# A change to a kernel

A Trainium2 kernel in Tile. Each change is traced through the code before it is run; then its result is given, and at the end why.

## The inputs

From the reference program:

~~~python
D_MODEL = 1024
BATCH = 1
SEQ = 512
DEPTH = 2
CHUNK = 64
N_MIXERS = 2
N_CONV_LAYERS = (DEPTH + 1) // 2
N_SSD_LAYERS = DEPTH // 2
N_MOD = 6
EPS = 1e-6
SC_WIDTH = 3
M_EXPAND = 2
M_D_INNER = M_EXPAND * D_MODEL
M_HEAD_DIM = 64
M_N_HEADS = M_D_INNER // M_HEAD_DIM
M_N_GROUPS = 8
M_HEADS_PER_GROUP = M_N_HEADS // M_N_GROUPS
M_D_STATE = 128
M_CONV_WIDTH = 4
M_CONV_DIM = M_D_INNER + 2 * M_N_GROUPS * M_D_STATE
M_IN_DIM = M_D_INNER + M_CONV_DIM + M_N_HEADS
SSD_CHUNK = CHUNK
D_FF = -(-8 * D_MODEL // (3 * 256)) * 256
DEPTH_2 = 1
HEAD_DIM = 64
A_HEADS = 8
A_KV_HEADS = 2
A_WINDOW = 128
B_HEADS = 8
B_KV_GROUPS = 2
CMP_BLOCK = 32
CMP_STRIDE = 16
CMP_HIDDEN = 256
SLC_BLOCK = 64
SLC_TOPK = 16
NSA_WINDOW = 512
NUM_BUCKETS = 32
MAX_DISTANCE = 128
D_FF_2 = 2816
CONV_WIDTH = 3
Q_BLOCK = 128
NEG = -1e30
BIG = 1e30
A_Q_DIM = A_HEADS * HEAD_DIM
A_KV_DIM = A_KV_HEADS * HEAD_DIM
B_Q_DIM = B_HEADS * HEAD_DIM
B_KV_DIM = B_KV_GROUPS * HEAD_DIM
def setup_inputs(seed=0):
    out = dict(first_inputs(seed))
    for name, value in second_inputs(seed + 1).items():
        if name != "x":
            out[name + "_2"] = value
    return out
def setup_inputs(seed=0):
    import zlib
    import numpy as np
    out = dict(_drawn_inputs(seed))
    spreads = {}
    factors = {'m_conv_b': 7.031,
     'm_d': 3.149,
     'm_norm_g': 8.0,
     'norm_mix_2': 8.0,
     'attn_sinks_2': 64.0,
     'cmp_pos_k_2': 8.0,
     'cmp_pos_v_2': 11.042,
     'norm_ffn_2': 4.268,
     'conv_b_2': 8.0}
    for name, (base, spread) in spreads.items():
        noise = np.random.default_rng([zlib.crc32(name.encode()), seed]).standard_normal(out[name].shape)
        drawn = base * np.exp(spread * noise) if base else spread * noise
        out[name] = __import__('jax').numpy.asarray(drawn.astype(out[name].dtype))
    for name, factor in factors.items():
        out[name] = (out[name] * factor).astype(out[name].dtype)
    return out
~~~

## The kernel

This version passes the check below. Parts that the changes do not touch are left out, as marked.

~~~python
import math
from contextlib import ExitStack
import numpy as np
import concourse.bass as bass
import concourse.tile as tile
from concourse import mybir
from concourse._compat import with_exitstack
from concourse.masks import make_identity
import concourse._compat as _compat
def _warn_once_fixed(msg, *args, **kwargs):
    pass
_compat.warn_once_per_call_stack = _warn_once_fixed
_compat.log.warn_once_per_call_stack = _warn_once_fixed
try:
    import concourse.bass as _b
    _b.log.warn_once_per_call_stack = _warn_once_fixed
except Exception:
    pass
F32 = mybir.dt.float32
F32R = mybir.dt.float32r
BF16 = mybir.dt.bfloat16
AF = mybir.ActivationFunctionType
OP = mybir.AluOpType
PSUM = bass.MemoryType.PSUM
EPS = 1e-6
D = 1024
T = 512
FF = 2816
KD = 8
KF = 22
def dram(ap, off, pat):
    return bass.AP(tensor=ap.tensor, offset=ap.offset + off, ap=pat)
class WeightStream:
    def __init__(self, nc, pool, raw_bufs, split_bufs):
        self.nc, self.pool = nc, pool
        self.rb, self.sb = raw_bufs, split_bufs
        self.items, self.subs = [], []
        self.loaded = self.split = self.used = 0
    def add(self, loads, shape, subs):
        self.items.append({"loads": loads, "shape": shape, "raw": None})
        for s in subs:
            self.subs.append((len(self.items) - 1, s))
    def add_in(self, w, cols, kd=KD, group=128):
        n = sum(c for _, c in cols)
        row = w.shape[-1]
        loads, o = [], 0
        for c0, c in cols:
            loads.append(((slice(None), slice(o, o + c)), dram(w, c0, [[row, 128], [128 * row, kd], [1, c]])))
            o += c
        subs = [(slice(None), slice(j, min(j + group, n))) for j in range(0, n, group)]
        self.add(loads, [kd, n], subs)
    def add_out(self, w, half, k0, nk):
        row = w.shape[-1]
        src = dram(w, k0 * 128 * row + half * 512, [[row, 128], [128 * row, nk], [1, 512]])
        subs = [(slice(j, min(j + 2, nk)), slice(None)) for j in range(0, nk, 2)]
        self.add([((slice(None), slice(None)), src)], [nk, 512], subs)
    def _load(self, upto):
        while self.loaded < min(upto + 1, len(self.items)):
            it = self.items[self.loaded]
            a, b = it["shape"]
            raw = self.pool.tile([128, 2048], F32, name="wraw", bufs=self.rb)
            it["raw"] = raw[:, :a * b].rearrange("p (a b) -> p a b", b=b)
            for (sa, sb), src in it["loads"]:
                self.nc.sync.dma_start(it["raw"][:, sa, sb], src)
            self.loaded += 1
    def _split(self, upto):
        while self.split < min(upto + 1, len(self.subs)):
            i, s = self.subs[self.split]
            self._load(i)
            raw = self.items[i]["raw"][:, s[0], s[1]]
            a, b = raw.shape[1], raw.shape[2]
            h = self.pool.tile([128, 1024], F32R, name="wh", bufs=self.sb)
            l = self.pool.tile([128, 1024], F32R, name="wl", bufs=self.sb)
            h = h[:, :a * b].rearrange("p (a b) -> p a b", b=b)
            l = l[:, :a * b].rearrange("p (a b) -> p a b", b=b)
            self.nc.scalar.activation(h, raw, AF.Copy)
            self.nc.vector.tensor_tensor(l, raw, h.bitcast(F32), OP.subtract)
            self.subs[self.split] = (i, (h, l))
            last = self.split + 1 == len(self.subs) or self.subs[self.split + 1][0] != i
            self.split += 1
            if last:
                self._load(i + self.rb)
    def prefetch(self, n):
        self._split(self.used + n - 1)
    def get(self, ahead=None):
        k = self.used
        self.used += 1
        self._split(k + (self.sb - 1 if ahead is None else ahead))
        return self.subs[k][1]
@with_exitstack
def kernel_body(ctx: ExitStack, tc: tile.TileContext, I, out, stop=None):
    nc = tc.nc
    pe, act, dve, pool, sync = nc.tensor, nc.scalar, nc.vector, nc.gpsimd, nc.sync
    const = ctx.enter_context(tc.tile_pool(name="const", bufs=1))
    wpool = ctx.enter_context(tc.tile_pool(name="wpool", bufs=3))
    keep = ctx.enter_context(tc.tile_pool(name="keep", bufs=1))
    phase = {}
    dpool = ctx.enter_context(tc.tile_pool(name="dpool", bufs=1, space=bass.MemoryType.DRAM))
    ctx.enter_context(tc.manual_schedule())
    ws = WeightStream(nc, wpool, 2, 4)
    def ps(name="ps"):
        return phase["psum"][1].tile([128, 512], F32, name=name, bufs=phase["banks"][name])
    def open_pool(key, name, **kw):
        st = ExitStack()
        phase[key] = (st, st.enter_context(tc.tile_pool(name=name, bufs=1, **kw)))
    def open_psum(name, **banks):
        if "psum" in phase:
            close_pool("psum")
        phase["banks"] = banks
        open_pool("psum", name, space=PSUM)
    def close_pool(key):
        phase.pop(key)[0].close()
    def work(shape, name, bufs=1, dt=F32):
        return phase["work"][1].tile(shape, dt, name=name, bufs=bufs)
    def hidden():
        return phase["hid"][1].tile([128, T], F32, name="hid", bufs=phase["nhid"])
    def tmp(name="t512", bufs=None, n=512, dt=F32):
        return work([128, n], name, bufs or phase.get("ntmp", 4), dt)
    def col(name="c1", bufs=8, n=1):
        return keep.tile([128, n], F32, name=name, bufs=bufs)
    open_psum("psum0", ps=5, py=2, pf=1)
    ident = const.tile([128, 128], F32, name="ident")
    make_identity(nc, ident)
    ones = const.tile([128, 128], F32, name="ones")
    nc.gpsimd.memset(ones, 1.0)
    def plan():
        def outw(w, nk):
            for half in range(2):
                for k in range(0, nk, 4):
                    ws.add_out(w, half, k, min(4, nk - k))
# ... lines 131 to 149 left out
        def cmp_w1(w, i):
            ws.add([((slice(None), slice(None)), dram(w, i * 512 * 256, [[256, 128], [128 * 256, 4], [1, 256]]))],
                   [4, 256], [(slice(None), slice(None))])
# ... lines 153 to 176 left out
    def columns(src, rows, name, where=const):
        dst = where.tile([128, rows], F32, name=name)
        parts = []
        for r0 in range(0, rows, 128):
            n = min(128, rows - r0)
            t = work([128, 128], "tcol", 9)
            pool.dma_start(t[:n], dram(src, r0 * 128, [[128, n], [1, 128]]))
            parts.append((r0, n, t))
        def rest():
            for r0, n, t in parts:
                p = ps()
                pe.transpose(p[:, :n], t[:n], ident[:n, :n])
                dve.tensor_copy(dst[:, r0:r0 + n], p[:, :n])
        return dst, rest
    open_pool("ada", "ada")
    open_pool("work", "w0")
    c_col = const.tile([128, 8], F32, name="c_col")
    t8 = work([8, 128], "t8")
    sync.dma_start(t8, dram(I["c"], 0, [[128, 8], [1, 128]]))
    p0 = ps()
    pe.transpose(p0[:, :8], t8, ident[:8, :8])
    act.activation(c_col, p0[:, :8], AF.Silu)
    mod = dpool.tile([24, 512], F32, name="mod")
    ada_ps = {}
    def ada_tile(shape, name, bufs):
        return phase["ada" if "ada" in phase else "work"][1].tile(shape, F32, name=name, bufs=bufs)
    def ada_load(n, s, bufs, queue):
        t = ada_tile([128, 2048], "big", bufs)
        queue.dma_start(t.rearrange("p (k c) -> p k c", k=2),
                        dram(I["ada_w"], 2 * s * 128 * 12288 + n * D, [[12288, 128], [128 * 12288, 2], [1, D]]))
        return t
    ada_in = {}
    def ada_begin(n):
        i, s, k = n // 6, (n // 3) % 2, n % 3
        b, g = ada_tile([128, 512], "yg", 4)[:64], None
        dve.memset(b, 0.0)
        for q in range(2):
            sync.dma_start(b[32 * q:32 * q + 1, :], dram(I["ada_b"], n * D + q * 512, [[512, 1], [1, 512]]))
        if k == 1:
            dve.tensor_scalar(b, b, 1.0, None, op0=OP.add)
        if k:
            g = ada_tile([128, 512], "yg", 4)[:64]
            dve.memset(g, 1.0)
            for q in range(2):
                sync.dma_start(g[32 * q:32 * q + 1, :], dram(I["norm_g"], (4 * i + 2 * s + k - 1) * D + q * 512, [[512, 1], [1, 512]]))
        ada_in[n] = b, g
    def ada_step(n, s, raw, tag="py"):
        if s == 0:
            ada_ps[n] = ps(tag)
            for q in range(2):
                pe.matmul(ada_ps[n][32 * q:32 * q + 32, :], ones[32 * q:32 * q + 1, :32], ada_in[n][0][32 * q:32 * q + 1, :],
                          start=True, stop=False, tile_position=(32 * q, 32 * q))
        for k in range(2):
            for q in range(2):
                z = 32 * (2 * k + q)
                pe.matmul(ada_ps[n][z:z + 32, :], c_col[:, 2 * s + k:2 * s + k + 1].to_broadcast([128, 32]),
                          raw[:, D * k + 512 * q:D * k + 512 * q + 512], start=(s == 0 and k == 1), stop=(s == 3),
                          tile_position=(0, z))
    def ada_end(n):
        g, p = ada_in.pop(n)[1], ada_ps.pop(n)
        o = ada_tile([128, 512], "yg", 4)[:64]
        act.activation(o, p[64:], AF.Copy)
        dve.tensor_tensor(o, o, p[:64], OP.add)
        if g is not None:
            dve.tensor_tensor(o, o, g, OP.mult)
        for q in range(2):
            sync.dma_start(mod[2 * n + q:2 * n + q + 1, :], o[32 * q:32 * q + 1, :])
        return o
    class Ada:
        def __init__(self, rows, bufs):
            self.todo = [(n, s) for n in rows for s in range(4)]
            self.bufs, self.ready = bufs, []
            ada_begin(rows[0])
            for _ in range(bufs):
                self.load()
        def load(self):
            n = len(self.ready)
            if n < len(self.todo):
                self.ready.append(ada_load(*self.todo[n], self.bufs, pool))
        def step(self):
            if self.todo:
                n, s = self.todo.pop(0)
                ada_step(n, s, self.ready.pop(0))
                self.load()
                if s == 3:
                    ada_end(n)
                    if self.todo:
                        ada_begin(n + 1)
    def row(name, n):
        t = work([128, D], name)
        pool.dma_start(t, dram(mod[0:1, 0:1], n * D, [[0, 128], [1, D]]))
        return t
    def bcast(name, src, off, n=D):
        t = work([128, n], name)
        pool.dma_start(t, dram(src, off, [[0, 128], [1, n]]))
        return t
    x = []
    saved = dpool.tile([T, D], F32, name="saved")
    def open_x(name, src):
        open_pool("x", name, side="right")
        x[:] = [phase["x"][1].tile([128, D + 1], F32, name=f"x{b}") for b in range(4)]
        for b in range(4):
            pool.memset(x[b][:, D:], 32.0 * math.sqrt(EPS))
            sync.dma_start(x[b][:, :D], dram(src, b * 128 * D, [[D, 128], [1, D]]))
    open_pool("early", "early", side="right")
    early = phase["early"][1]
    mhalf = const.tile([128, 8], F32, name="mhalf")
    pool.memset(mhalf, -0.5)
    def rsqrt(v, n=1):
        y = col(f"r{n}", 4, n)
        pool.tensor_tensor(y, v, mhalf[:, :n], OP.pow)
        return y
    def mean_square(src, n, name="ms"):
        m = col(name, 6)
        junk = work([128, D + 1], "junk", 1, BF16)
        act.activation(junk[:, :n], src, AF.Square, scale=1.0 / 32.0, accum_out=m)
        return m
    class Split:
        def __init__(self):
            self.h = [keep.tile([128, 4, T], F32R, name=f"xh{i}") for i in range(2)]
            self.l = [keep.tile([128, 4, T], F32R, name=f"xl{i}") for i in range(2)]
            self.first = []
        def H(self, kt):
            return self.h[kt // 4][:, kt % 4, :]
        def L(self, kt):
            return self.l[kt // 4][:, kt % 4, :]
    hx = {}
    def hrow(b):
        if "hrow" not in phase or b % 2 == 0:
            phase["hrow"] = ada_tile([128, 2 * D], "big", phase["nbig"])
        return phase["hrow"][:, b % 2 * D:b % 2 * D + D]
    def scale_rows(b, A):
        h = hx[b] = hrow(b)
        if len(A) == 1:
            dve.tensor_tensor(h, x[b][:, :D], A[0], OP.mult)
        else:
            for i in range(2):
                sl = slice(512 * i, 512 * i + 512)
                dve.tensor_tensor(h[:, sl], x[b][:, sl], A[i], OP.mult)
    def diagonal(r):
        d = work([128, 128], "diag", 2)
        dve.tensor_scalar(d, ident, r, None, op0=OP.mult)
        return d
    def turn(b, diag, B, X, tag):
        h = hx.pop(b)
        r = []
        for i in range(2):
            p = ps(tag)
            for k in range(4):
                kt = 4 * i + k
                o = p[:, k * 128:(k + 1) * 128]
                if B is not None:
                    lhsT, rhs = B(kt)
                    pe.matmul(o, lhsT, rhs, start=True, stop=False)
                pe.matmul(o, h[:, kt * 128:(kt + 1) * 128], diag, start=(B is None), stop=True)
            p3 = p.rearrange("p (k t) -> p k t", k=4)
            act.activation(X.h[i][:, :, b * 128:(b + 1) * 128], p3, AF.Copy)
            r.append(p3)
        return r
    def low(b, r, X):
        sl = slice(b * 128, (b + 1) * 128)
        for i in range(2):
            dve.tensor_tensor(X.l[i][:, :, sl], r[i], X.h[i][:, :, sl].bitcast(F32), OP.subtract)
    def shift_rows(n):
        t = work([8, 128], "shift")
        pool.dma_start(t, dram(mod[0:1, 0:1], n * D, [[128, 8], [1, 128]]))
        return lambda kt: (t, ident[:8, kt:kt + 1].to_broadcast([8, 128]))
    def gemm_in(X, w, p, n=128, nk=KD, o=0):
        wh, wl = w
        for kt in range(nk):
            a, b = wh[:, kt, o:o + n], wl[:, kt, o:o + n]
            pe.matmul(p[:n], a, X.H(kt), start=(kt == 0), stop=False)
            pe.matmul(p[:n], a, X.L(kt), start=False, stop=False)
            pe.matmul(p[:n], b, X.H(kt), start=False, stop=(kt == nk - 1))
        return p
    def gemm_half(X, w, p, n, half):
        wh, wl = w
        s = slice(256 * half, 256 * half + 256)
        for kt in range(KD):
            a, b = wh[:, kt, :n], wl[:, kt, :n]
            pe.matmul(p[:n, s], a, X.H(kt)[:, s], start=(kt == 0), stop=False)
            pe.matmul(p[:n, s], a, X.L(kt)[:, s], start=False, stop=False)
            pe.matmul(p[:n, s], b, X.H(kt)[:, s], start=False, stop=(kt == KD - 1))
    class First:
        def __init__(self, X, ns):
            self.X, self.ns, self.w, self.p = X, ns, [], []
        def begin(self, upto):
            while len(self.w) < min(upto, len(self.ns)):
                i = len(self.w)
                self.w.append(ws.get(len(self.ns) - 1 - i))
                self.p.append(ps())
                gemm_half(self.X, self.w[i], self.p[i], self.ns[i], 0)
        def end(self):
            for i, n in enumerate(self.ns):
                gemm_half(self.X, self.w[i], self.p[i], n, 1)
                if i < len(self.ns) - 1:
                    ws.prefetch(i + 1)
            self.X.first = list(zip(self.p, self.ns))
    def gx(X, n=128, tag="ps"):
        if X.first:
            p, m = X.first.pop(0)
            assert m == n
            return p
        return gemm_in(X, ws.get(), ps(tag), n=n)
    TAIL = 4
    class OutHalf:
        def __init__(self, hid, nk, half, bufs=5):
            self.hid, self.nk, self.half, self.bufs = hid, nk, half, bufs
            self.banks = None
            self.tail = TAIL if half else 2
            self.parts, self.W, self.k = {}, {}, 0
        def split(self, k):
            if k < self.nk and k not in self.parts:
                h = work([128, T], "hh", self.bufs, F32R)
                l = work([128, T], "hl", self.bufs, F32R)
                act.activation(h, self.hid[k], AF.Copy)
                dve.tensor_tensor(l, self.hid[k], h.bitcast(F32), OP.subtract)
                self.parts[k] = (h, l)
        def mm(self, k, b):
            if self.banks is None:
                self.banks = [ps(t) for t in (("py", "py", "pf", "ps") if self.half else ("ps",) * 4)]
            h, l = self.parts[k]
            wh, wl = self.W[k]
            s = slice(b * 128, (b + 1) * 128)
            pe.matmul(self.banks[b], h[:, s], wh, start=(k == 0), stop=False)
            pe.matmul(self.banks[b], h[:, s], wl, start=False, stop=False)
            pe.matmul(self.banks[b], l[:, s], wh, start=False, stop=(k == self.nk - 1))
        def weights(self, k):
            if k % 2 == 0:
                w = ws.get(2 if self.half and k > self.nk - self.tail else None)
                for j in range(2):
                    self.W[k + j] = (w[0][:, j, :], w[1][:, j, :])
        def early(self, upto, last=6):
            k = self.k
            while k < upto:
                self.split(k)
                if k + 1 < last:
                    self.split(k + 1)
                self.weights(k)
                for b in range(4):
                    self.mm(k, b)
                k += 1
            self.k = k
# ... lines 420 to 430 left out
                for k in range(nk - self.tail, nk):
                    self.mm(k, b)
                done(b, self.banks[b])
    def sublayer_out(hid, nk, G, A, B, first=None, gain=None, save=False, begun=None):
        yg, ss, t, r1, ms, dg, tp = {}, {}, {}, {}, {}, {}, {}
        X = Split() if first else None
        F = First(X, first) if first else None
        def half_done(b, bank):
            if gain is not None:
                xb = x[b][:, :512]
                dve.scalar_tensor_tensor(xb, bank, gain, xb, op0=OP.mult, op1=OP.add)
                return
            m = mean_square(bank, 512)
            ss[b] = col("ss", 4)
            pool.tensor_scalar(ss[b], m, EPS, None, op0=OP.add)
            yg[b] = work([128, 512], "yg", 4)
            dve.tensor_tensor(yg[b], bank, G[:, :512], OP.mult)
        def stats(b, bank):
            if gain is not None:
                t[b] = bank
                return
            m = mean_square(bank, 512)
            t[b] = tmp()
            dve.tensor_tensor(t[b], bank, G[:, 512:], OP.mult)
            v = col("v1", 4)
            pool.tensor_tensor(v, m, ss[b], OP.add)
            r1[b] = rsqrt(v)
        def update(b):
            lo, hi = x[b][:, :512], x[b][:, 512:D]
            if gain is None:
                dve.scalar_tensor_tensor(lo, yg[b], r1[b], lo, op0=OP.mult, op1=OP.add)
            dve.scalar_tensor_tensor(hi, t[b], gain if gain is not None else r1[b], hi, op0=OP.mult, op1=OP.add)
            if save:
                pool.dma_start(saved[b * 128:(b + 1) * 128, :], x[b][:, :D])
            ms[b] = mean_square(x[b], D + 1)
        def normed(b):
            ms[b] = rsqrt(ms[b])
            if first:
                scale_rows(b, [A])
        def tail_done(b, bank):
            if not first:
                stats(b, bank)
                update(b)
# ... lines 474 to 489 left out
            if b == 3:
# ... lines 491 to 493 left out
                finish_first(X, F, B, dg, tp, lambda: dg.__setitem__(3, diagonal(ms[3])))
        (begun or OutHalf(hid, nk, 0)).run(half_done)
        OutHalf(hid, nk, 1).run(tail_done)
        return X
    def finish_first(X, F, B, dg, tp, last_diag):
        if 1 not in tp:
            tp[1] = turn(1, dg[1], B, X, "ps")
            low(1, tp[1], X)
        F.begin(2)
        tp[2] = turn(2, dg[2], B, X, "py")
        low(2, tp[2], X)
        last_diag()
        F.begin(4)
        tp[3] = turn(3, dg[3], B, X, "py")
        low(3, tp[3], X)
        F.end()
    def conv(src, taps, bias):
        y = tmp()
        n = len(taps)
        act.activation(y, src, AF.Identity, bias=bias, scale=taps[-1])
        for d in range(1, n):
            dve.scalar_tensor_tensor(y[:, d:], src[:, :T - d], taps[n - 1 - d], y[:, d:], op0=OP.mult, op1=OP.add)
        return y
# ... lines 517 to 531 left out
                hid.append(h)
        return hid
    def swiglu(X, fill=None):
        hid = []
        for j in range(0, KF, 2):
            g = []
            for _ in range(2):
                p = gx(X)
                t = tmp()
                act.activation(t, p, AF.Silu)
                g.append(t)
            if fill and j:
                fill()
            for i, t in enumerate(g):
                p = gx(X)
                if fill and j > 2:
                    fill()
                h = hidden()
                dve.tensor_tensor(h, t, p, OP.mult)
                hid.append(h)
        return hid
    def ssd(X):
        wp = phase["work"][1]
        G, R, P = 8, 4, 64
        upper = work([128, 128], "upper")
        pool.memset(upper, 1.0)
        pool.affine_select(upper, upper, pattern=[[1, 128]], compare_op=OP.is_ge, fill=0.0, base=0,
                           channel_multiplier=-1)
        brow = work([128, 32], "brow")
        arow = work([128, 32], "arow")
        drow = work([128, 32], "drow")
# ... lines 563 to 573 left out
        S = [128, 4, 32]
        v, u, s, s2, q, dt = (work([128, 128], n) for n in ("dv", "du", "dte", "ds", "dq", "dt"))
        cs, dte, dec, csT = u, s, s2, dtT
        csd = dpool.tile([32, T], F32, name="csd")
        def b3(r):
            return r[:, None, :].to_broadcast(S)
        def r3(t):
            return t.rearrange("p (c h) -> p c h", c=4)
# ... lines 582 to 600 left out
        def sum_step():
            pc = ps()
            pe.matmul(pc[:, :128], upper, v, start=True, stop=True)
            pe.matmul(pc[:, 128:256], ones, v, start=True, stop=True)
            dve.tensor_copy(cs, pc[:, :128])
            dve.tensor_tensor(dte, pc[:, 128:256], cs, OP.subtract)
            act.activation(dte, dte, AF.Exp)
            act.activation(dec, pc[:, 128:256], AF.Exp)
            dve.tensor_tensor(dte, dte, dt, OP.mult)
        def row_step():
            pt = ps()
            for c in range(4):
                pe.matmul(pt[:32, 128 * c:128 * c + 128], v[:, 32 * c:32 * c + 32], upper, start=True, stop=True)
            act.activation(csT[:32], pt[:32], AF.Copy)
            pool.dma_start(csd, csT[:32])
            load_cs(0)
# ... lines 617 to 619 left out
        def gemm(n):
            banks[n] = gx(X, tag={4: "py", 5: "pf"}.get(n % 6, "ps"))
        def pre(g, i):
            f = (2 * g, 2 * g + 1, 16 + g, 24 + g)[i]
            st.setdefault(g, {})[f"y{i}"] = conv(banks.pop(6 * g + i), [mconv[:, 32 * k + f:32 * k + f + 1] for k in range(4)],
                                                 mconvb[:, f:f + 1])
        def fin(g, i):
            d = st[g]
            name = ("x0", "x1", "B", "C")[i]
            d[name] = work([128, T], "f" + name, 2 if i < 2 else 1)
            act.activation(d[name], d.pop(f"y{i}"), AF.Silu)
        def post(g, i):
            if i < 4:
                pre(g, i)
                fin(g, i)
            else:
                z = st[g][f"z{i - 4}"] = work([128, T], "z", 2)
                act.activation(z, banks.pop(6 * g + i), AF.Silu)
        def cut(c):
            return slice(128 * c, 128 * c + 128)
        def decays(g):
            d = st[g]
            csb = d["csb"]
            seg = d["seg"] = work([128, R, T], "seg")
            for h in range(R):
                for c in range(4):
                    k = 32 * c + 4 * g + h
                    dve.tensor_scalar(seg[:, h, cut(c)], csb[:, h, cut(c)], cs[:, k:k + 1], 0.0,
                                      op0=OP.subtract, op1=OP.min)
        def seg_exp(g):
            seg = st[g]["seg"]
            act.activation(seg, seg, AF.Exp)
        def ce_exp(g):
            d = st[g]
            csb = d["csb"]
            ce = d["ce"] = work([128, R, 384], "ce")
            act.activation(ce, csb[:, :, 128:], AF.Exp)
            load_cs(g + 1)
        def load_cs(g):
            if g < G:
                csb = st.setdefault(g, {})["csb"] = work([128, R, T], "csb")
                pool.dma_start(csb, dram(csd[0:1, 0:1], 4 * g * T, [[0, 128], [T, R], [1, T]]))
        def part1(g):
            d = st[g]
            p = ps()
            for c in range(4):
                pe.matmul(p[:, cut(c)], d["B"][:, cut(c)], d["C"][:, cut(c)], start=True, stop=True)
            mm = work([128, T], "mm", 2)
            dve.tensor_tensor(mm.rearrange("p (c t) -> p c t", c=4), p.rearrange("p (c t) -> p c t", c=4),
                              upper[:, None, :].to_broadcast([128, 4, 128]), OP.mult)
            dve.tensor_tensor(d["seg"], d["seg"], mm[:, None, :].to_broadcast([128, R, T]), OP.mult)
            dve.tensor_tensor(d["ce"], d["ce"],
                              d["C"][:, None, 128:].to_broadcast([128, R, 384]), OP.mult)
        def turn_b(g):
            d = st[g]
            p = ps()
            for c in range(3):
                pe.transpose(p[:, cut(c)], d["B"][:, cut(c)], ident)
            bt = d["bt"] = work([128, 384], "bt")
            act.activation(bt, p[:, :384], AF.Copy)
# ... lines 680 to 692 left out
        def part3(g):
# ... lines 694 to 697 left out
            for c in range(3):
                if c != 1:
                    p = ps()
                pp.append(p[:, 256 * (c % 2):256 * (c % 2) + 256])
                pe.matmul(pp[c], d["bt"][:, cut(c)], d["xde"][:, c, :], start=True, stop=True)
            for c in range(3):
                S1 = work([128, 256], "state", 3)
# ... lines 705 to 712 left out
        def part4(g, j):
            d = st[g]
            p = ps("py")
            for e in range(2):
                h = 2 * j + e
                for c in range(4):
                    o = p[64 * e:64 * e + 64, cut(c)]
                    pe.matmul(o, d["xdt"][:, c, 64 * h:64 * h + 64], d["seg"][:, h, cut(c)], start=True, stop=(c == 0),
                              tile_position=(0, 64 * e))
                    if c:
                        pe.matmul(o, d["S"][c][:, 64 * h:64 * h + 64], d["ce"][:, h, cut(c - 1)], start=False, stop=True,
                                  tile_position=(0, 64 * e))
            y = tmp()
            f = 2 * g + j
# ... lines 727 to 731 left out
        def part5(g):
            d = st[g]
            p = ps("pf" if g == G - 1 else "ps")
            for c in range(4):
                for j in range(2):
                    pe.matmul(p[:, c:c + 1], d[f"sq{j}"][:, cut(c)], ones[:, :1], start=(j == 0), stop=(j == 1))
            v = col("v4", 2, 4)
            dve.tensor_scalar(v, p[:, :4], EPS, None, op0=OP.add)
            d["r"] = rsqrt(v, 4)
        def part6(g):
            d = st.pop(g)
            p = ps("pf" if g == G - 1 else "ps")
            for c in range(4):
                pe.matmul(p[:, cut(c)], d["r"][:, c:c + 1].to_broadcast([128, 128]), ident, start=True, stop=True)
            for j in range(2):
                h = hidden()
                f = 2 * g + j
                dve.scalar_tensor_tensor(h, d[f"z{j}"], mnorm[:, f:f + 1], p, op0=OP.mult, op1=OP.mult)
                hid.append(h)
        todo = {}
        def at(n, *fs):
            todo.setdefault(n, []).extend(fs)
        def do(f, *a):
            return lambda: f(*a)
# ... lines 756 to 764 left out
        for g in range(1, G):
# ... lines 766 to 776 left out
            at(n + 5, do(post, g, 5))
            if not end:
                at(n + 5, do(part3, g), do(part1, g))
            if not end:
                at(n + 7, do(part4, g, 0), do(part4, g, 1))
                at(n + 8, do(part5, g))
# ... lines 783 to 785 left out
        for n in range(6 * G):
            gemm(n)
            for f in todo.pop(n, []):
                f()
        out.early(1)
# ... lines 791 to 832 left out
    def attention(X):
        att = phase["att"][1]
        yB = att.tile([128, 4, T], F32, name="yB")
        def near_bias(k):
            t = work([128, 8, 256], "bias")
            pool.dma_start(t, dram(bias_rep[0:1, 0:1, 0:1], 127 + 8 * k * 384, [[16 * 384 - 1, 128], [384, 8], [1, 256]]))
            return t
# ... lines 840 to 855 left out
        def halves(e):
            return slice(64 * e, 64 * e + 64), slice(64 - 64 * e, 128 - 64 * e)
        def q_stack(p, g):
            r = []
            a, b = halves(g)
            for e in range(2):
                t = work([128, T], "qs", 8, F32R)
                o = halves(e)[0]
                act.activation(t[a], p[o], AF.Copy, scale=0.125)
                dve.scalar_tensor_tensor(t[b], p[o], 0.125, t[a].bitcast(F32), op0=OP.mult, op1=OP.subtract)
                r.append(t)
            return r
        def k_stack(p, n):
            l = work([128, T], f"kl{n}", 1, F32R)
            r = []
            for g in range(2):
                h = work([128, T], f"kh{n}", 2, F32R)
                a, b = halves(g)
                act.activation(h[a], p[a], AF.Copy)
                act.activation(h[b], p[a], AF.Copy)
                dve.tensor_tensor(l[a], p[a], h[a].bitcast(F32), OP.subtract)
                r.append((h, l))
            return r
        def qk(out, q, k, g, keys):
            a = halves(g)[0]
            pe.matmul(out, q, k[0][:, keys], start=True, stop=False)
            pe.matmul(out, q[a], k[1][a, keys], start=False, stop=True)
        def v_copy(p):
            t = tmp()
            act.activation(t, p, AF.Copy)
            return t
        def v_stack(t, n):
            q = ps()
            for c in range(4):
                pe.transpose(q[:, 128 * c:128 * c + 128], t[:, 128 * c:128 * c + 128], ident)
            v = work([128, 2, 4, 128], f"v{n}", 1, F32R)
            q4 = q.rearrange("p (c g e) -> p g c e", c=4, g=2)
            for g in range(2):
                act.activation(v[:, g, :, :64], q4[:, g], AF.Copy)
                dve.tensor_tensor(v[:, g, :, 64:], q4[:, g], v[:, g, :, :64].bitcast(F32), OP.subtract)
            return v
        def gemm_steps(out, n=128, X=X, nk=KD, w=None, o=0):
            wh, wl = w or ws.get(2)
            p = ps("pf")
            for kt in range(nk):
                a, b = wh[:, kt, o:o + n], wl[:, kt, o:o + n]
                pe.matmul(p[:n], a, X.H(kt), start=(kt == 0), stop=False)
                pe.matmul(p[:n], a, X.L(kt), start=False, stop=False)
                pe.matmul(p[:n], b, X.H(kt), start=False, stop=(kt == nk - 1))
                yield
            out.append(p)
        class Compress:
            def __init__(self, z, pos, key):
                self.z, self.pos, self.key = z, pos, key
                t = att.tile([128, T], F32, name="ga", bufs=8)
                u = att.tile([128, T], F32, name="ga", bufs=8)
                self.blk, self.u = t[:, :256], t[:, 256:]
                self.h, self.l = u[:, :256].bitcast(F32R), u[:, 256:].bitcast(F32R)
                self.prepare(0)
            def prepare(self, s):
                blk = self.blk.rearrange("p (m g c) -> p m g c", m=4, g=2)
                pool.memset(blk[:, :, :, 31:], 0.0)
                for g in range(2):
                    a = self.z[g][:, 8 * s:8 * s + 8]
                    a = bass.AP(tensor=a.tensor, offset=a.offset, ap=[list(a.ap[0]), [2, 4], [16, 31]])
                    dve.tensor_tensor(blk[:, :, g, :31], a, self.pos[:, 4 * s:4 * s + 4, None].to_broadcast([128, 4, 31]),
                                      OP.add)
                act.activation(self.h, self.blk, AF.Copy)
                dve.tensor_tensor(self.l, self.blk, self.h.bitcast(F32), OP.subtract)
# ... lines 925 to 939 left out
            def gelu(self, p):
                h, u = self.blk[:64], self.u[:64]
                act.activation(h, p, AF.Copy)
                act.activation(u, p, AF.Square)
                dve.tensor_scalar(u, u, 0.044715, 1.0, op0=OP.mult, op1=OP.add)
                dve.tensor_tensor(u, u, h, OP.mult)
                act.activation(u, u, AF.Tanh, scale=math.sqrt(2 / math.pi))
                dve.scalar_tensor_tensor(h, u, 1.0, h, op0=OP.add, op1=OP.mult)
            def hidden(self):
                p = ps()
                for j in range(2):
                    pe.transpose(p[:, 64 * j:64 * j + 64], self.blk[:64, 128 * j:128 * j + 128], ident[:64, :64])
                self.hT = self.u[:, :128]
                act.activation(self.hT, p[:, :128], AF.Copy, scale=0.5)
                later(2, self.out)
# ... lines 955 to 980 left out
            def __init__(self, pairs):
                self.pairs = pairs
            def H(self, kt):
                return self.pairs[kt // 2][0][:, kt % 2, :]
            def L(self, kt):
                return self.pairs[kt // 2][1][:, kt % 2, :]
        def fillers():
            b = []
            def wait(key, n):
                while done[key] < n:
                    yield "unit"
            cmp = []
            for key, pos in (("kc", pos_k), ("vc", pos_v)):
# ... lines 994 to 996 left out
                for g in range(2):
                    t = att.tile([128, T], F32, name="ga", bufs=8)
# ... lines 999 to 1003 left out
            def k_sel():
                yield from gemm_steps(b)
                val["ks"] = k_stack(b.pop(), 1)
            def v_sel():
                yield from gemm_steps(b)
                t = v_copy(b.pop())
                later(3, lambda: val.__setitem__("vs", v_stack(t, 1)))
# ... lines 1011 to 1014 left out
                def turned():
                    p = ps()
                    for c in range(4):
                        pe.transpose(p[:, 24 * c:24 * c + 24], t[:24, 128 * c:128 * c + 128], ident[:24, :24])
                    gates = work([128, 4, 3, 8], "gates")
                    dve.tensor_scalar(gates, p[:, :96].rearrange("p (c h b) -> p c b h", c=4, h=8), 1.0, 0.5,
                                      op0=OP.add, op1=OP.mult)
                    val["gates"] = gates
                later(3, turned)
            def queries(g):
                r = []
                for _ in range(2):
                    yield from gemm_steps(b)
                    r += q_stack(b.pop(), g)
                val[f"qB{g}"] = r
            def products():
                yield from k_sel()
                yield from v_sel()
                yield from gate()
                yield from wait("S", 4)
                yield from queries(0)
# ... lines 1036 to 1053 left out
            YA = Parts(yA)
            for h in range(2):
                a = []
                for _ in range(4):
                    yield from gemm_steps(b)
                    t = att.tile([128, T], F32, name="ga", bufs=8)
# ... lines 1060 to 1067 left out
            for i in range(8):
                yield from gemm_steps(b)
                if i % 2 == 0:
                    t = att.tile([128, 2, T], F32R, name="ya", bufs=4).bitcast(F32)
# ... lines 1072 to 1074 left out
        fill = fillers()
        soon = []
        def later(n, f):
            soon.append([n, f])
        def tick():
            r = next(fill, "end")
            if r != "unit":
                for e in list(soon):
                    e[0] -= 1
                    if e[0] < 0:
                        soon.remove(e)
                        e[1]()
            return r
        def pump(n):
            while n > 0 and tick() not in ("unit", "end"):
                n -= 1
        def drain(key):
            while key not in val:
                assert tick() != "unit"
        class Unit:
            def __init__(self, kind, g, qb):
                self.kind, self.g, self.qb = kind, g, qb
                self.nk = {"a": 256 if qb else 128, "c": 32}.get(kind, 128 * (qb + 1))
                self.nb = max(1, self.nk // 128)
                self.per = min(4, 512 // self.nk)
                self.hs = slice(4 * g, 4 * g + 4)
                self.P = [None] * 4
                self.t = {}
                self.banks = 4 // self.per
                self.z = None
            def scores(self, i):
# ... lines 1106 to 1108 left out
                else:
                    drain(f"qB{g}")
                    q = val[f"qB{g}"]
                    if "b" not in bias:
                        bias["b"] = near_bias(1)
                q = [t[:, 128 * qb:128 * qb + 128] for t in (q[4 * g:4 * g + 4] if kind == "a" else q)]
# ... lines 1115 to 1119 left out
                if kind == "c":
# ... lines 1121 to 1124 left out
                    P = work([128, 4, 32], "Pc", 2)
# ... lines 1126 to 1144 left out
                for r in range(self.per * i, self.per * i + self.per):
                    P = self.P[r] = Pi[:, (r % self.per) * nk:(r % self.per) * nk + nk]
# ... lines 1147 to 1174 left out
            def weights(self):
# ... lines 1176 to 1181 left out
                if kind != "a":
                    drain("gates")
                    dve.tensor_tensor(z, z, val["gates"][:, self.qb, "csw".index(kind), self.hs], OP.mult)
                if kind == "c" and self.qb == 0:
                    dve.tensor_scalar(z, z, late, None, op0=OP.mult)
                d = self.d = work([128, 4, 128], "wdiag", 1)
                dve.tensor_tensor(d, ident[:, None, :].to_broadcast([128, 4, 128]), z[:, :, None].to_broadcast([128, 4, 128]),
                                  OP.mult)
            def turn(self, c):
                n = min(128, self.nk)
                p = ps()
                for r in range(4):
                    P = self.P[:, r, :] if self.kind == "c" else self.P[r]
                    pe.matmul(p[:n, 128 * r:128 * r + 128], P[:, n * c:n * c + n], self.d[:, r, :], start=True, stop=True)
                h = work([128, T], "pth", 2, F32R)
                l = work([128, T], "ptl", 2, F32R)
                act.activation(h[:n], p[:n], AF.Copy)
                dve.tensor_tensor(l[:n], p[:n], h[:n].bitcast(F32), OP.subtract)
                self.t[c] = h[:n], l[:n]
            def values(self, c):
                kind, g, qb, nb = self.kind, self.g, self.qb, self.nb
                key = {"a": "vA", "c": "vc", "s": "vs", "w": "vw"}[kind]
                drain(key)
                if kind in "ac" and c == 0:
                    Y[0] = ps("py")
                kb0 = qb + 1 - nb if kind == "a" else 0
                v = val[key][:, g, :] if kind == "c" else val[key][:, g, kb0 + c, :]
                h, l = self.t.pop(c)
                pe.matmul(Y[0], v, h, start=(kind in "ac" and c == 0), stop=False)
                pe.matmul(Y[0], v, l, start=False, stop=(kind in "aw" and c == nb - 1))
                if kind in "aw" and c == nb - 1:
                    return self.collect, Y[0]
            def collect(self, Yb):
# ... lines 1215 to 1222 left out
                if self.kind == "a":
                    if qb == 0:
                        yA.append([att.tile([128, 2, T], F32R, name="ya", bufs=4) for _ in range(2)])
# ... lines 1226 to 1229 left out
        Y = [None]
        val["qA"] = []
        for _ in range(4):
            val["qA"] += q_stack(gx(X), len(val["qA"]) // 4)
        val["kA"] = k_stack(gx(X), 0)
        t = v_copy(gx(X))
        open_psum("psum1", ps=4, py=2, pf=2)
        units = [Unit("a", g, qb) for g in range(2) for qb in range(4)]
        units += [Unit(k, g, qb) for g in range(2) for qb in range(4) for k in "csw"]
# ... lines 1239 to 1243 left out
        slot = None
        for d in sorted(due, reverse=True):
            for u in reversed(due[d]):
                for i in reversed(range(u.banks)):
                    slot = d if slot is None or d < slot else slot
                    while len(tasks.get(slot, [])) >= PER_SLOT and slot > -3:
                        slot -= 1
                    tasks.setdefault(slot, []).insert(0, (u, i))
# ... lines 1252 to 1275 left out
        while tick() != "end":
            pass
        open_psum("psum2", ps=5, py=2, pf=1)
        return yB, ga, gb
    PER_SLOT = 2
    def pace(i):
        return 6 if i < 14 else 4
    class Split4:
        def __init__(self, y, name):
            self.h = work([128, 4, T], name + "h", 1, F32R)
            self.l = work([128, 4, T], name + "l", 1, F32R)
            act.activation(self.h, y, AF.Copy)
            dve.tensor_tensor(self.l, y, self.h.bitcast(F32), OP.subtract)
        def H(self, kt):
            return self.h[:, kt, :]
        def L(self, kt):
            return self.l[:, kt, :]
    def merge(yB, ga, gb):
        YB = Split4(yB, "yb")
        hid = []
        for k in range(8):
            if k % 2 == 0:
                w = ws.get()
            p = gemm_in(YB, w, ps(), nk=4, o=128 * (k % 2))
            h = hidden()
            dve.scalar_tensor_tensor(h, gb[k], 1.0, p, op0=OP.add, op1=OP.mult)
            dve.tensor_tensor(h, h, ga[k], OP.add)
            hid.append(h)
        return hid
# ... lines 1305 to 1316 left out
    bias_row = dpool.tile([16, 384], F32, name="bias_row")
    bias_rep = dpool.tile([128, 16, 384], F32, name="bias_rep")
    cmp_bias = const.tile([128, 8, 55], F32, name="cmp_bias")
    tables = bias_tables()
    next(tables)
    raws = {}
    for n in (1, 0):
        ada_begin(n)
        raws[n] = [ada_load(n, s, 4, sync) for s in range(4)] if n else []
        if n:
            open_x("x0", I["x"])
    next(tables)
    for p in params:
        p[1]()
    rows = {}
    for n in (1, 0):
        for s in range(4):
            ada_step(n, s, raws[n][s], "pf")
            if n:
                raws[0].append(ada_load(0, s, 4, sync))
        if n:
            ws._load(ws.rb - 1)
            rows[1] = ada_end(1)
            A = []
            for q in range(2):
                p = ps()
                pe.matmul(p, ones[32 * q:32 * q + 1, :], rows[1][32 * q:32 * q + 1, :], start=True, stop=True)
                A.append(p)
            r0 = [rsqrt(mean_square(x[b], D + 1)) for b in range(4)]
            dg = {b: diagonal(r0[b]) for b in range(2)}
    scale_rows(0, A)
    rows[0] = ada_end(0)
    scale_rows(1, A)
    def B(kt):
        q = kt // 4
        return rows[0][32 * q:32 * q + 1, 128 * (kt % 4):128 * (kt % 4) + 128], ones[32 * q:32 * q + 1, :]
    X = Split()
    F = First(X, [128] * 4)
    tp = {}
    for b in range(4):
        if b < 2:
            tp[b] = turn(b, dg[b], B, X, "py")
            low(b, tp[b], X)
            scale_rows(b + 2, A)
            dg[b + 2] = diagonal(r0[b + 2])
    finish_first(X, F, B, dg, tp, lambda: None)
    ada = Ada((2, 3, 4), 4)
    close_pool("work")
    phase["nhid"] = 8
    open_pool("hid", "h0")
    open_pool("work", "w1")
    hid = []
    def fill_a(k):
        ada.step()
    for j in range(0, 8, 2):
        k = 3 * (j // 2)
        cs = []
        for _ in range(2):
            p = gx(X)
            t = tmp()
            act.activation(t, p, AF.Copy)
            cs.append(t)
        fill_a(k)
        ys = []
        for i in range(2):
            p = gx(X)
            u = tmp()
            dve.tensor_tensor(u, cs[i], p, OP.mult)
            f = j + i
# ... lines 1386 to 1393 left out
    X = sublayer_out(hid, 8, row("rowG", 2), row("rowA", 4), shift_rows(3), [128] * 4)
    close_pool("work")
    close_pool("hid")
    close_pool("ada")
    phase.update(nhid=KF, nbig=1)
    open_pool("hid", "h5")
    open_pool("work", "w9")
    ada = Ada(range(5, 12), 1)
    hid = swiglu(X, ada.step)
    X = sublayer_out(hid, KF, row("rowG", 5), row("rowA", 7), shift_rows(6), [32, 128, 128, 128])
    close_pool("work")
# ... lines 1405 to 1414 left out
    X = sublayer_out(hid, 16, row("rowG", 8), row("rowA", 10), shift_rows(9), [128] * 4, begun=begun)
# ... lines 1416 to 1421 left out
    X = sublayer_out(hid, KF, row("rowG", 11), bcast("rowA", I["norm_mix_2"], 0), None, [128] * 4, save=True)
# ... lines 1423 to 1440 left out
    X = sublayer_out(hid, 8, None, bcast("rowA", I["norm_ffn_2"], 0), None, [128] * 4, gain=0.5)
# ... lines 1442 to 1452 left out
_INS = ['x', 'c', 'ada_w', 'ada_b', 'norm_g', 'a_w_in', 'a_conv_w', 'a_w_out', 'm_w_in', 'm_conv_w', 'm_conv_b',
# ... lines 1454 to 1457 left out
_OUTS = [((1, 512, 1024), 'float32')]
def _onehot():
    import numpy as _np
    def bucket(d):
        if d < 16:
            return d
        return min(31, 16 + int(math.log(d / 16) / math.log(8) * 16))
# ... lines 1465 to 1473 left out
_CONSTS = {"t5_onehot": _onehot()}
def kernel(**inputs):
# ... lines 1476 to 1482 left out
    for name in _INS + list(_CONSTS):
        a = _np.ascontiguousarray(_CONSTS[name] if name in _CONSTS else inputs[name])
        arrays[f"in_{name}_dram"] = a
        args[name] = nc.dram_tensor(f"in_{name}_dram", a.shape, _mybir.dt.from_np(a.dtype), kind="ExternalInput").ap()
    outs = [nc.dram_tensor(f"out_{i}_dram", s, _mybir.dt.from_np(_np.dtype(d)), kind="ExternalOutput").ap()
# ... lines 1488 to 1493 left out
~~~

## The check

Each version is built for the chip and then run in the instruction-level simulator with its race detector on. The run must end, and the outputs must be finite and agree with the reference within bounds. A version can fail by a data race, a semaphore race, a deadlock, NaN or inf, wrong values, a read of memory that it has not written, or a refusal by the build. The simulator fills memory that was never written with NaN and refuses most reads of bytes that still belong to an earlier tile. Tile gives a tile its slot at its first write; tiles of one tag take their slots in the order in which the code first writes them, while other ready work may be reordered; a deadlock over slots is found when the kernel is built. The race detector takes semaphore waits and drains, with what follows from them, as order. Queue order serves between TensorE's matmuls and transposes, except in the row-tile case below; on another engine it does not order a compute instruction's write after an earlier compute instruction's read, whatever the distance. It also counts as data races, when nothing orders them, two engines on one PSUM bank and 32-partition quadrant, reads included; two matmuls from different row tiles of one tiling mode into one bank and quadrant; and two Pool instructions in which different Q7 cores both read or both write the same 16 partitions, the cores being counted from each operand's start partition. A wait on an engine's compute instruction covers its earlier compute instructions. Most reads of SBUF or PSUM bytes last written under another tensor's name are refused, padding included.

## Change 1, to the kernel above

~~~diff
--- before.py
+++ after.py
@@ -197,7 +197,7 @@
     pe.transpose(p0[:, :8], t8, ident[:8, :8])
     act.activation(c_col, p0[:, :8], AF.Silu)
     mod = dpool.tile([24, 512], F32, name="mod")
-    ada_ps = {}
+    ada_ps, ada_acc = {}, {}
     def ada_tile(shape, name, bufs):
         return phase["ada" if "ada" in phase else "work"][1].tile(shape, F32, name=name, bufs=bufs)
     def ada_load(n, s, bufs, queue):
@@ -220,9 +220,9 @@
             for q in range(2):
                 sync.dma_start(g[32 * q:32 * q + 1, :], dram(I["norm_g"], (4 * i + 2 * s + k - 1) * D + q * 512, [[512, 1], [1, 512]]))
         ada_in[n] = b, g
-    def ada_step(n, s, raw, tag="py"):
+    def ada_first(n, s, raw):
         if s == 0:
-            ada_ps[n] = ps(tag)
+            ada_ps[n] = ps("pf")
             for q in range(2):
                 pe.matmul(ada_ps[n][32 * q:32 * q + 32, :], ones[32 * q:32 * q + 1, :32], ada_in[n][0][32 * q:32 * q + 1, :],
                           start=True, stop=False, tile_position=(32 * q, 32 * q))
@@ -232,11 +232,32 @@
                 pe.matmul(ada_ps[n][z:z + 32, :], c_col[:, 2 * s + k:2 * s + k + 1].to_broadcast([128, 32]),
                           raw[:, D * k + 512 * q:D * k + 512 * q + 512], start=(s == 0 and k == 1), stop=(s == 3),
                           tile_position=(0, z))
-    def ada_end(n):
+    def ada_first_end(n):
         g, p = ada_in.pop(n)[1], ada_ps.pop(n)
         o = ada_tile([128, 512], "yg", 4)[:64]
         act.activation(o, p[64:], AF.Copy)
         dve.tensor_tensor(o, o, p[:64], OP.add)
+        if g is not None:
+            dve.tensor_tensor(o, o, g, OP.mult)
+        return o
+    def ada_step(n, s, raw):
+        if s == 0:
+            ada_acc[n] = ada_tile([128, D], "acc", 1)
+        acc = ada_acc[n]
+        for k in range(2):
+            c = c_col[:, 2 * s + k:2 * s + k + 1]
+            r = raw[:, D * k:D * k + D]
+            if s == 0 and k == 0:
+                dve.tensor_scalar(acc, r, c, None, op0=OP.mult)
+            else:
+                dve.scalar_tensor_tensor(acc, r, c, acc, op0=OP.mult, op1=OP.add)
+    def ada_end(n):
+        (b, g), acc, p = ada_in.pop(n), ada_acc.pop(n), ps("py")
+        for q in range(2):
+            pe.matmul(p[32 * q:32 * q + 32, :], ones[:, :32], acc[:, 512 * q:512 * q + 512], start=True, stop=True,
+                      tile_position=(0, 32 * q))
+        o = ada_tile([128, 512], "yg", 4)[:64]
+        dve.tensor_tensor(o, p[:64], b, OP.add)
         if g is not None:
             dve.tensor_tensor(o, o, g, OP.mult)
         for q in range(2):
@@ -246,7 +267,6 @@
         def __init__(self, rows, bufs):
             self.todo = [(n, s) for n in rows for s in range(4)]
             self.bufs, self.ready = bufs, []
-            ada_begin(rows[0])
             for _ in range(bufs):
                 self.load()
         def load(self):
@@ -254,14 +274,16 @@
             if n < len(self.todo):
                 self.ready.append(ada_load(*self.todo[n], self.bufs, pool))
         def step(self):
+            if ada_acc:
+                n, = ada_acc
+                if n not in ada_in:
+                    ada_begin(n)
+                elif not self.todo or self.todo[0][0] != n:
+                    ada_end(n)
             if self.todo:
                 n, s = self.todo.pop(0)
                 ada_step(n, s, self.ready.pop(0))
                 self.load()
-                if s == 3:
-                    ada_end(n)
-                    if self.todo:
-                        ada_begin(n + 1)
     def row(name, n):
         t = work([128, D], name)
         pool.dma_start(t, dram(mod[0:1, 0:1], n * D, [[0, 128], [1, D]]))
@@ -443,7 +465,7 @@
             m = mean_square(bank, 512)
             ss[b] = col("ss", 4)
             pool.tensor_scalar(ss[b], m, EPS, None, op0=OP.add)
-            yg[b] = work([128, 512], "yg", 4)
+            yg[b] = ada_tile([128, 512], "yg", 4)
             dve.tensor_tensor(yg[b], bank, G[:, :512], OP.mult)
         def stats(b, bank):
             if gain is not None:
@@ -544,7 +566,7 @@
                 fill()
             for i, t in enumerate(g):
                 p = gx(X)
-                if fill and j > 2:
+                if fill and j:
                     fill()
                 h = hidden()
                 dve.tensor_tensor(h, t, p, OP.mult)
@@ -1331,12 +1353,12 @@
     rows = {}
     for n in (1, 0):
         for s in range(4):
-            ada_step(n, s, raws[n][s], "pf")
+            ada_first(n, s, raws[n][s])
             if n:
                 raws[0].append(ada_load(0, s, 4, sync))
         if n:
             ws._load(ws.rb - 1)
-            rows[1] = ada_end(1)
+            rows[1] = ada_first_end(1)
             A = []
             for q in range(2):
                 p = ps()
@@ -1345,7 +1367,7 @@
             r0 = [rsqrt(mean_square(x[b], D + 1)) for b in range(4)]
             dg = {b: diagonal(r0[b]) for b in range(2)}
     scale_rows(0, A)
-    rows[0] = ada_end(0)
+    rows[0] = ada_first_end(0)
     scale_rows(1, A)
     def B(kt):
         q = kt // 4
@@ -1367,7 +1389,8 @@
     open_pool("work", "w1")
     hid = []
     def fill_a(k):
-        ada.step()
+        for _ in range(2 if k == 10 else 1):
+            ada.step()
     for j in range(0, 8, 2):
         k = 3 * (j // 2)
         cs = []
~~~

### Trace

1. The hunks in order.
   - `ada_acc` dict added.
   - `ada_step(…, tag)` becomes `ada_first`, fixed to `"pf"`.
   - `ada_end` splits: `ada_first_end` keeps the `p[64:]` + `p[:64]` form and drops the two `mod` DMAs. The new `ada_step` sums into a `[128, D]` tile "acc" (bufs=1) on DVE. The new `ada_end` uses one "py" bank, `ones` and `b`.
   - `Ada.__init__` loses `ada_begin(rows[0])`; `step` begins and ends rows lazily.
   - `yg[b]` in `half_done` now comes from `ada_tile`.
   - `swiglu` fills for `j` instead of `j > 2`.
   - The prologue calls the renamed functions; `fill_a` steps twice at k == 10.

2. Prologue. For n = 1, then 0, `ada_first` issues the same matmuls as before into "pf". `ada_first_end(1)` returns `o`, read at rows 0 and 32 for A, and `rows[0]` feeds `B`. The `mod` rows 0 to 3 are no longer written. Does anything read them? The printed readers are `row` with 2, 4, 5, 7, 8, 10, 11 and `shift_rows` with 3, 6, 9. The lowest is n = 2, DRAM rows 4 and 5. Closed for the printed readers.

3. Arithmetic of `ada_step`. `raw` is `[128, 2048]`, with k at columns `D*k`, holding weight rows (2s+k)*128+p. `c_col[:, 2s+k]` holds c at (2s+k)*128+p, so pairing is right. At s=0, k=0, `tensor_scalar(acc, r, c, None, op0=mult)` writes all 1024 columns, so nothing unwritten is read. Seven more `scalar_tensor_tensor(acc, r, c, acc)` follow, in place with identical patterns. Both tensors and the fp32 `[128,1]` pointer scalar are in SBUF from partition 0, so no quadrant mismatch. The Trainium skill says DVE's drain does not make a same-engine read-after-write safe (VectorE page); acc is a Tile tile whose accesses are tracked, so Tile emits the waits on each chained step.

4. `ada_end` matmul. lhsT `ones[:, :32]` is K=128, M=32; rhs is acc `[128, 512]`; output partitions 32q to 32q+31 at tile_position (0, 32q). Both are fp32. Each output row is the partition sum, in columns 512q onward. N = 512 fits one 2 KiB bank. Does the second `start=True` spoil the first? The PSUM page says the cleared region is bank × written quadrants, and q=0 and q=1 are different quadrants; nothing accumulates either. The row tile is the same, so no row-tile collision.

5. `tensor_tensor(o, p[:64], b, OP.add)` has one PSUM input, which is legal. `b` is zero over 64 partitions, then rows 0 and 32 get the bias, and k == 1 adds 1. Rows 0 and 32 of `o` become sum + bias (+1), times g. Only those go to `mod`. The former bias matmul is replaced exactly. `p[:64]` is fully written by the two matmuls. Values close, up to fp32 summation order.

6. Step counts for `Ada((2,3,4), 4)`. There are 12 items.
   - Call 1: `ada_acc` is empty; does (2,0).
   - Call 2: acc holds 2, not in `ada_in`, so `ada_begin(2)`, then (2,1).
   - Calls 3 and 4: `todo[0][0]` is 2, no end.
   - Call 5: `todo[0]` is (3,0), so `ada_end(2)`, then acc for 3.
   - Call 12: (4,3). Call 13: `todo` is empty, so `ada_end(4)`.

   Thirteen calls are needed. `fill_a(k)` shows k = 0, 3, 6, 9; the other calls are in left-out lines. Passing code needed all 12 for `row("rowA", 4)`, and k = 3*(j//2) gives three values per trip, which suggests 0 to 11 with 10 doubled: 13. The left-out lines prevent a proof that 10 occurs.

7. Step counts for `Ada(range(5,12), 1)`: 28 items, so 29 calls. Before: `j` true for j=2..20 gives 10, and j>2 gives 9*2 = 18, total 28. Now 10 + 10*2 = 30. Call 28 does (11,3), call 29 does `ada_end(11)`, and call 30 finds both empty. `n, = ada_acc` always sees one key, since `ada_end` pops before the next s=0. All `mod` writes are emitted before `row("rowG", 5)`. Tile tracks the DRAM tile, so the Pool reads wait for the sync writes.

8. Can "acc" with bufs=1 lock? The new acc's first write at call 5 waits for the two matmuls of `ada_end(2)`. Those wait for DVE work of call 4 and for a "py" slot. The "py" holders are earlier `turn` outputs, read by ACT and DVE before. Every edge goes back in program order, so there is no cycle. Across phases acc moves from the ada pool to w9; row 4 is ended before the ada pool closes, given step 6.

9. "big" readers move from PE to DVE. With bufs=1 the next Pool DMA waits for call n's two DVE operations, and call n+1 waits for the DMA. `self.load()` follows `ada_step`, so the last reader is already emitted. `hrow` takes "big" only in `sublayer_out`, after call 28. This costs stalls only.

10. "yg" rotation, bufs=4. A row uses b, g, o (b, o for k=0), and b now lives until `ada_end`. The most held is b, g, the new o and perhaps the previous o under DMA: four. In the first sublayer, `yg[0..3]` need all four ada slots, while `update` releases them only in the second half. Earlier holders are b, g, o of row 4 and o of row 3 (each o only awaiting its sync DMA). Nothing later in the program holds one, so it closes.

11. Space. In the w1 phase the ada pool gains 4 KiB and work loses the 8 KiB "yg". In w9, acc adds 4 KiB. Printed parts: wpool 48, Split 32, x about 16.1, hid 44; work has big 8, acc 4, yg 8, t512 8, hh/hl 20, rowG/rowA 8, junk 2, diag 1, shift 0.5. That is about 199.6 KiB, plus const and keep columns of a few KiB, partly left out, against about 208 KiB. The full total cannot be formed; the printed part fits with some room. In the w0 phase the ada pool may also be 4 KiB larger, but hid and hh/hl are absent there.

12. Neighbouring hazards. The ACT copy of `p[64:]` is gone from the later rows, so one fewer engine touches the bank; PE writes, then DVE reads, ordered through p. No Pool compute was added. The removed `tag` argument has no printed caller left.

13. Weighing. No certain fault appears. The riskiest new access is the read of `mod` row 4 (and row 11) after the delayed `ada_end`. It is closed by `for _ in range(2 if k == 10 else 1)` and by the 30 fills against 29 needed. Remaining doubt is the w9 space and the unseen `fill_a` calls. The forecast is that the version passes.

Verdict before the run: it passes the check (chance of passing: 84 in 100).

### Result

The version passed the check.

## Why change 1 passed

A near version deadlocked:

~~~text
DeadlockException: Deadlock detected!
Tile wraw_1671 (needed by I-1672, InstDMACopy from kernel.py::64) is waiting for a slot of tag 'wraw' (without tag= or offset=, a tile's tag is its name) of pool 'wpool' (bufs=2); all of that tag's slots are held by wraw_1491, wraw_1569.
Tile yg_1644 (needed by I-1645, InstTensorTensor from kernel.py::469) is waiting for a slot of tag 'yg' (without tag= or offset=, a tile's tag is its name) of pool 'ada' (bufs=4); all of that tag's slots are held by yg_1318, yg_1323, yg_1618, yg_1631.
[cut]
~~~

From that version to this one:

~~~diff
--- before.py
+++ after.py
@@ -567,5 +567,5 @@
             for i, t in enumerate(g):
                 p = gx(X)
-                if fill and j > 2:
+                if fill and j:
                     fill()
                 h = hidden()
@@ -1390,5 +1390,6 @@
     hid = []
     def fill_a(k):
-        ada.step()
+        for _ in range(2 if k == 10 else 1):
+            ada.step()
     for j in range(0, 8, 2):
         k = 3 * (j // 2)
~~~

The fragile place is the delayed end of row 4. `step` calls `ada_end(n)` only when `self.todo[0][0] != n` or `todo` is empty, so `Ada((2, 3, 4), 4)` with 12 items needs 13 calls. Until then `b` and `g` from `ada_begin(4)` hold two of the four "yg" slots of pool `ada`, and this change makes `half_done` take its four `yg[b]` from that same tag. `for _ in range(2 if k == 10 else 1)` supplies the thirteenth call before `sublayer_out`.

The near version made one call per fill. Row 4 stayed in `ada_acc`, and its `ada_end` would come only at the first `ada.step` inside `swiglu`, after the sublayer. The message shows it: `yg_1644`, at the `half_done` multiply, waits while `yg_1318`, `yg_1323` (likely row 4's `b` and `g`) and `yg_1618`, `yg_1631` (likely `yg[0]`, `yg[1]`) hold every slot. The `yg[b]` are freed only by `update`, in the second half. The `wraw` wait is likely the weight stream stuck behind it. The rule, slots freed only after a tile's last access, fits the message and the code.

`if fill and j` gives 30 calls against 29 needed, so `ada_end(11)` also runs; its lack alone was not run.

On a chip. No chip run of this version is shown, and a pass in the simulator leaves that open.

The trace in hindsight. The forecast was right. Step 6 decided it, with 13 calls needed for 12 items, and step 10 applied it to the slots: `yg[0..3]` need all four, and row 4's tiles have no later holder. Step 7 recounts correctly: 10 + 18 = 28 fills before, 10 + 20 = 30 now, 29 needed. Step 6 rested on left-out `fill_a` calls, guessing that k runs from 0 to 11; the pass, beside the near version's deadlock, settles that k = 10 occurs. The pass also settles the w9 space doubt of step 11. Step 13 named the `mod` read as the riskiest access, while the near run met the "yg" slots first; for row 4 the same line closes both.

To carry over. When a change defers the closing step of a staged computation by one call, recount the calls before each consumer, and check which slots the unfinished stage still holds if other tiles now share its tag.
